# A change to a kernel

A Trainium2 kernel in raw Bass. Each change is traced through the code before it is run; then its result is given, and at the end why.

## The inputs

From the reference program:

~~~python
D_MODEL = 1024
BATCH = 1
SEQ = 128
DEPTH = 2
DEC_BATCH = 1
DEC_SEQ = 512
PAST_LEN = 128
GRID_W = 64
N_DIR = 2
N_ADA = 6
RMS_EPS = 1e-6
N_A_LAYERS = (DEPTH + 1) // 2
N_B_LAYERS = DEPTH // 2
A_HEADS = 8
A_DK = D_MODEL // 16
A_DV = D_MODEL // A_HEADS
A_CHUNK = 64
A_QK = A_HEADS * A_DK
A_V = A_HEADS * A_DV
A_COLS = 2 * A_QK + 2 * A_V + 2 * N_DIR * A_HEADS
B_HEAD_DIM = 64
B_HEADS = D_MODEL // B_HEAD_DIM
B_LORA_W = 64
B_LORA_A = 64
B_LORA_G = 128
B_DECAY_SCALE = 0.606531
B_LN_EPS = 64e-5
D_FF = 128 * ((8 * D_MODEL // 3 + 127) // 128)
N_EXPERTS = 8
TOP_K = 2
D_FF_EXPERT = D_FF // 2
kernel_name = 'bidir_mlstm_rwkv7_prefix_diffusion_step'
~~~

The reference program's inputs, by name, type and shape:

~~~text
x_prompt: float32 [1, 128, 1024]
x_sample: float32 [1, 512, 1024]
state_mlstm_C: float32 [1, 1, 2, 8, 64, 128]
state_mlstm_n: float32 [1, 1, 2, 8, 64]
state_mlstm_m: float32 [1, 1, 2, 8]
state_rwkv_S: float32 [1, 1, 2, 16, 64, 64]
c: float32 [1, 1024]
c_ctx: float32 [1024]
w_ada: float32 [2, 1024, 6144]
b_ada: float32 [2, 6144]
g_norm1: float32 [2, 1024]
g_norm2: float32 [2, 1024]
w_m_in: float32 [1, 1024, 3104]
b_m_in: float32 [1, 3104]
g_m_head: float32 [1, 1024]
w_m_out: float32 [1, 1024, 1024]
mu_rwkv: float32 [1, 6, 1024]
w_rkv: float32 [1, 3, 1024, 1024]
w_decay0: float32 [1, 2, 1024]
w_decay1: float32 [1, 2, 1024, 64]
w_decay2: float32 [1, 2, 64, 1024]
w_iclr0: float32 [1, 2, 1024]
w_iclr1: float32 [1, 2, 1024, 64]
w_iclr2: float32 [1, 2, 64, 1024]
w_gate1: float32 [1, 1024, 128]
w_gate2: float32 [1, 128, 1024]
k_k: float32 [1, 1024]
k_a: float32 [1, 1024]
r_k: float32 [1, 16, 64]
g_ln_x: float32 [1, 1024]
b_ln_x: float32 [1, 1024]
w_rwkv_out: float32 [1, 1024, 1024]
w_ff_gu: float32 [1, 1024, 5632]
w_ff_down: float32 [1, 2816, 1024]
w_router: float32 [1, 1024, 8]
b_router: float32 [1, 8]
w_exp_gu: float32 [1, 8, 1024, 2816]
w_exp_down: float32 [1, 8, 1408, 1024]
g_final: float32 [1024]
~~~

## The kernel

This version passes the check below. Parts that the changes do not touch are left out, as marked.

~~~python
from contextlib import ExitStack
import numpy as np
import concourse.bass as bass
from concourse import mybir
F32 = mybir.dt.float32
ALU = mybir.AluOpType
ACT = mybir.ActivationFunctionType
AX = mybir.AxisListType
P = 128
D = 1024
KT = D // P
LAT, CTX = 512, 128
# ... lines 13 to 16 left out
AH, DK, DV = 8, 64, 128
CH = TOK // P
BH, HD = 16, 64
# ... lines 20 to 22 left out
DFF = 2816
FT = DFF // P
NE = 8
ET = DFF // 2 // P
IN_TILES = 26
CAP = 192
# ... lines 29 to 34 stand in the diff
_at = 0
for _name, _w in (("ident", 128), ("ones", 128), ("headones", 128), ("headmean", 128), ("center", 128),
# ... lines 37 to 41 left out
VEC = {}
# ... lines 43 to 48 left out
N_VEC = _at
class Steps:
    def __init__(self, sem, names):
        self.sem, self.names, self.at = sem, names, {n: k + 1 for k, n in enumerate(names)}
        assert len(self.at) == len(names)
# ... lines 54 to 58 left out
    def wait(self, eng, name, lap=0):
        eng.wait_ge(self.sem, lap * len(self.names) + self.at[name])
# ... lines 61 to 157 left out
def build(nc, A):
    with ExitStack() as ctx:
# ... lines 160 to 166 left out
        vec = sb("vec", [P, N_VEC])
        wrouter = sb("wrouter", [P, KT, NE])
        scond = sb("scond", [P, KT, 32])
# ... lines 170 to 174 left out
        NA = 34560
        arena = sb("arena", [P, NA])
        PS = ctx.enter_context(nc.psum_tensor("PS", [P, 8, 512], F32))
        psf = PS[:].rearrange("p b n -> p (b n)")
        def cst(name, rows=slice(0, P)):
            a, w = CONST[name]
            return const[rows, a:a + w]
# ... lines 182 to 212 left out
        r.at = vaug_at + ADA_SLOTS * KT * 256 + 2 * 256
# ... lines 214 to 242 left out
        ada_region = arena[:, vaug_at:vaug_at + ADA_SLOTS * KT * 256 + 2 * 256]
# ... lines 244 to 249 stand in the diff
        hid_f = r(FT, TOK)
        sums_at = r.at
        ff_t = [r(KT // 2, HT) for _ in range(3)]
# ... lines 253 to 258 stand in the diff
        S1d, S2d, S4d = (r(FT // 2, P) for _ in range(3))
# ... lines 260 to 264 left out
        MA = r(UNITS, 2, HD)
        kbt_at = r.at
        KBt = r(UNITS, 2, HD)
        la_at = r.at
        LA = r(UNITS, 2, HD)
# ... lines 270 to 272 left out
        QM = r(UNITS, 2, HD)
        St = r(UNITS, HD)
        rkv1 = r(3, TOK)
        split = r.at
# ... lines 277 to 305 left out
        def eyes(i):
            return cst("eye64").unsqueeze(1).unsqueeze(1).to_broadcast([P, 2, len(PAIRS[i][0]), HD])
# ... lines 308 to 314 left out
        assert r.at <= split, (r.at, split)
        rkv_t = blocks(arena[:, r.at:], 3)
        assert r.at + 3 * KT // 2 * HT <= split + 3 * TOK
        r = Region()
        hn2 = r(KT, TOK)
        rout_t, rout_u = blocks(arena[:, 10 * TOK:], 3), rows4(arena[:, 16 * TOK:])
# ... lines 321 to 327 left out
        routed = r.at
# ... lines 329 to 331 left out
        r.at = routed
# ... lines 333 to 336 left out
        xe = r(KT, CAP)
# ... lines 338 to 343 stand in the diff
        slots_in, placed = sem("slots_in"), sem("placed")
# ... lines 345 to 348 left out
        ada_slab_ready = [sem(f"ada_slab_ready{k}") for k in range(ADA_SLOTS)]
        ada_slab1_ready = sem("ada_slab1_ready")
        ada_used, ada_copied, ada_t, ada_done = sem("ada_used"), sem("ada_copied"), sem("ada_t"), sem("ada_done")
# ... lines 352 to 354 left out
        norm_sq, norm_sum, norm_std = sem("norm_sq"), sem("norm_sum"), sem("norm_std")
# ... lines 356 to 373 left out
        mpe, mact, mdve, mpool = (Steps(sem(f"mlstm_{n}"), s) for n, s in zip(("pe", "act", "dve", "pool"), mlstm_steps()))
# ... lines 375 to 409 left out
        base, after = {}, []
        for name, slab_tiles in (("ada", [2] * 48), ("in", [2] * 13), ("mout", [2] * 4), ("ff", [2] * FT), ("ffd", [1] * 8),
                                 ("rkv", [2] * 12), ("lora", [2, 1]), ("rout", [2] * 4), ("moe", [2] * 15 * NE)):
            base[name] = after[-1] if after else 0
# ... lines 414 to 420 stand in the diff
            eng.wait_ge(slab_ready[n % RING], 16 * (n // RING + 1))
# ... lines 422 to 433 left out
        def ffd_slab(n):
            return ring[:, (FFD0 + n) % RING, :].rearrange("p (a kt n) -> p a kt n", a=2, kt=FT // 2)
# ... lines 436 to 439 left out
        def stream(sp, dram, first, count, width):
            n0 = slab_n["sp"]
            def load(k, slot):
                src = dram[k + first] if isinstance(k, int) else dram[bass.ds(k + first, 1)].rearrange("a p n -> p (a n)")
                sp.dma_start(ring[:, slot, 0:width], src).then_inc(slab_ready[slot], 16)
            need = lambda n: after[n - RING] if n >= RING else 0
            k = 0
            while k < count:
                rest = (count - k) // RING
                step = {need(n0 + k + RING * i + u) - need(n0 + k + RING * (i - 1) + u)
                        for i in range(1, rest) for u in range(RING)}
                if rest > 1 and len(step) == 1 and need(n0 + k) > 0:
                    grow = step.pop()
                    with sp.Fori(0, rest) as i:
                        for u in range(RING):
                            sp.wait_ge(tiles_done, i * grow + need(n0 + k + u))
                            load(i * RING + (k + u), (n0 + k + u) % RING)
                    k += rest * RING
                else:
                    if need(n0 + k):
                        sp.wait_ge(tiles_done, need(n0 + k))
                    load(k, (n0 + k) % RING)
                    k += 1
            slab_n["sp"] += count
# ... lines 464 to 473 left out
        def mm_tile(pe, a, w, src, kt_n, last_wait=None, each=None):
            for kt in range(kt_n):
# ... lines 476 to 479 left out
                for lo, hi in HALVES:
                    m = pe.matmul(acc(a)[:, lo:hi], w(kt), src(kt, lo, hi), start=kt == 0, stop=kt == kt_n - 1)
# ... lines 482 to 484 left out
        def _(sp):
            k8 = A["k8"]
            W8 = KT * 256
            def ada_load(g):
# ... lines 489 to 494 stand in the diff
            sp.dma_start(x[:], A["x"]).then_inc(loaded, 16)
# ... lines 496 to 502 left out
            sp.wait_ge(ada_used, 1)
            ada_load(2)
            sp.dma_start(wrouter[:], A["wrouter"]).then_inc(wrouter_in, 16)
            for k in range(IN_SLABS):
                if k + RING < IN_SLABS:
# ... lines 508 to 514 stand in the diff
            mdve.wait(sp, "m11")
            sp.dma_start(A["m_out"][0:32], gf[0:32, TOK - 1:TOK], allow_slow_non_contiguous=True).then_inc(out_done, 16)
# ... lines 517 to 519 left out
            in_dve.wait(sp, "C22", IN_SLABS - 1)
            in_act.wait(sp, "c1", IN_SLABS - 1)
# ... lines 522 to 532 stand in the diff
            stream(sp, k8, 99, 2, W8)
            sp.wait_ge(zero_stored, 16 * 4)
# ... lines 535 to 552 left out
            for j in range(KT):
# ... lines 554 to 556 left out
                else:
                    last_dve.wait(sp, "yg", KT - 2)
                    stream(sp, k8, 101, 1, W8)
# ... lines 560 to 562 left out
                if j + 2 < KT:
                    rkv_load(j + 2)
# ... lines 565 to 571 stand in the diff
                for k in range(per):
                    slot = (n0 + k) % RING
                    sp.wait_ge(tiles_done, e * 30 + after[n0 + k - RING])
                    if k < ET:
                        src = k8[bass.ds(e * ET + (105 + k), 1)].rearrange("a p n -> p (a n)")
                        w = W8
                    else:
                        src = A["exd"][bass.ds(e * 4 + (k - ET), 1)].rearrange("a p n -> p (a n)")
                        w = SLAB
                    sp.dma_start(ring[:, slot, 0:w], src).then_inc(slab_ready[slot], 16)
# ... lines 582 to 586 left out
        def _(pool):
            pool.wait_ge(loaded, 32)
            mpool.done(pool.memset(glow[0:64], 1.0), "ones")
            for d in range(2):
                rows = slice(32 * d, 32 * d + 32)
                heads = cst("ident")[rows, 32 * d:32 * d + AH].unsqueeze(2).to_broadcast([32, AH, 64])
# ... lines 593 to 596 left out
            def one_hot_rows(d):
                rows = cst("ident")[bot, 64 + d * 32:64 + d * 32 + AH]
                return pool.tensor_copy(ng[bot, d], rows.unsqueeze(2).to_broadcast([64, AH, P]))
            def spread(n):
                d, c = MGRP[n]
                pick = cst("ident")[0:64, d * 32:d * 32 + AH].unsqueeze(2).to_broadcast([64, AH, P])
                return pool.tensor_tensor(ng[0:64, d], pick, negG[0:64, c * P:(c + 1) * P].unsqueeze(1).to_broadcast([64, AH, P]), ALU.mult)
            def weigh_k(n):
                d, c = MGRP[n]
                return pool.tensor_tensor(kw[:, n % 2].rearrange("p (h k) -> p h k", h=AH), ktok[:, c].rearrange("p (h k) -> p h k", h=AH),
                                          colw[:, c, 0, d * 32:d * 32 + AH].unsqueeze(2).to_broadcast([P, AH, DK]), ALU.mult)
# ... lines 608 to 614 left out
            mpool.wait(pool, "hot1")
            mdve.wait(pool, "negG")
# ... lines 617 to 623 stand in the diff
            mdve.wait(pool, "cols1")
            mdve.wait(pool, "T14")
            mpool.done(weigh_k(0), "kw0")
            mpool.done(weigh_k(1), "kw1")
            for u in range(NU):
# ... lines 629 to 640 left out
                if hf == 0 and n - 2 in SECOND:
                    mact.wait(pool, f"rs{n - 2}")
                    hh = rows_of_heads(n - 2)
                    mpool.done(pool.tensor_tensor(hh, hh, ms[:, MGRP[n - 2][1]].unsqueeze(2).to_broadcast([P, AH, DV]), ALU.mult), f"hn{n - 2}")
            mdve.wait(pool, f"h{NU - 1}")
# ... lines 646 to 651 stand in the diff
                pool.dma_start(A["rows"].rearrange("(q p a) n -> q p (a n)", p=P, a=3)[q], zeros).then_inc(zero_stored, 16)
            pool.wait_ge(zero_stored, 16 * 4)
            for j in range(KT):
                off = lambda lv, n: cst("off")[:, OFF[lv] * HD:(OFF[lv] + 1) * HD].unsqueeze(1).to_broadcast([P, n, HD])
                off2 = cst("off")[:, 0:HD].unsqueeze(1).unsqueeze(1)
# ... lines 657 to 659 left out
                for i in range(3):
                    gram_dve.wait(pool, f"GB{i}", j)
                    masks.done(pool.tensor_tensor(of_pair(LTm[:, 0], i), of_pair(LA[:, :, 0], i), off2.to_broadcast([P, 2, len(PAIRS[i][0]), HD]), ALU.mult), f"off2{i}")
# ... lines 663 to 676 left out
            with pool.If(1 - dense):
                def rows(k, c):
                    return bass.IndirectOffsetOnAxis(ap=rows_i[:, k * CH + c:k * CH + c + 1].bitcast(mybir.dt.uint32), axis=0)
# ... lines 680 to 689 left out
        def _(pe):
# ... lines 691 to 702 left out
            def ada_group(group, bank):
                slab = ada_slab1 if group == 1 else ada_slab
                for q in range(4):
                    if group == 1:
                        pe.wait_ge(ada_slab1_ready, 64)
                    else:
                        pe.wait_ge(ada_slab_ready[q], 16 * max(group, 1))
                for kt in range(KT):
                    for q in range(4):
                        m = pe.matmul(PS[32 * q:32 * q + 32, bank, 0:256], scond[:, kt, :], slab[q][:, kt, :], start=kt == 0, stop=kt == KT - 1)
                m.then_inc(ada_used, 1)
            def ada_columns(group, bank):
                pe.wait_ge(ada_copied, group + 1)
# ... lines 716 to 721 stand in the diff
            ada_columns(1, 3)
# ... lines 723 to 730 left out
            def one_of_seven(name, k, n, src, tok, sums, each=None):
# ... lines 732 to 739 left out
                rhs = {"P1": src[:, 0:4, LO], "P2": src[:, 4:8, LO], "P3": src[:, 4:8, HI], "P5": tok[0], "P4": tok[2],
                       "P6": tok[1], "P7": src[:, 0:4, HI]}[name]
# ... lines 742 to 753 left out
            def normed(n, name, first):
                at = {"P1": 0, "P2": 4}.get(name)
                if not first or at is None:
                    return None
                return lambda i: pe.wait_ge(norm_done, 16 * n + 2 * (at + i) + 2)
# ... lines 759 to 765 left out
            for k in range(IN_SLABS):
                in_slab(k)
                g = ada_after(k)
                if g:
                    if g > 2:
                        pe.wait_ge(ada_done, g - 1)
# ... lines 772 to 784 stand in the diff
                src = (ws_r, gi)[kind]
                m = pe.transpose(PS[:, 6 + n // 8, (n % 8) * 64:(n % 8) * 64 + 64], src[0:64, c * P:(c + 1) * P],
                                 cst("ident", slice(0, 64))[:, 0:64])
# ... lines 788 to 799 left out
            for n, (c, kind) in enumerate(VK):
                if n >= 4:
                    (mdve if VK[n - 4][1] == "k" else mact).wait(pe, f"T{n - 4}")
                src = {"v0": v_[:, 0:4], "v1": v_[:, 4:8], "k": k_}[kind]
                for t in range(4):
                    m = pe.transpose(PS[:, n % 4, t * P:(t + 1) * P], src[:, t, c * P:(c + 1) * P], cst("ident"))
# ... lines 806 to 873 left out
            for k, n in enumerate(SECOND):
# ... lines 875 to 882 left out
                for h in range(AH):
                    m = pe.transpose(psf[:, (k % 3) * 1024 + h * P:(k % 3) * 1024 + (h + 1) * P], hs_t[:, c, h * DV:(h + 1) * DV], cst("ident"))
                mpe.done(m, f"hT{n}")
            mdve.wait(pe, "mo9")
            for k in range(4):
# ... lines 888 to 894 stand in the diff
                    if k == 0:
# ... lines 896 to 901 stand in the diff
            def ffd_bank_free(p, name):
                i = 7 * p + PRODUCTS.index(name) - 6
                if i < 0:
                    ffg_dve.wait(pe, KEPT_BY[SEVEN[7 + i]], FT - 1)
# ... lines 906 to 909 left out
            for p in range(4):
                w1, w2, first = ffd_slab(2 * p), ffd_slab(2 * p + 1), p == 0
                slab_wait(pe, FFD0 + 2 * p)
                if first:
                    ffg_dve.wait(pe, "h0", FT - 2)
                ffd_bank_free(p, "P1")
                ffd_pe.done(product(ffd_bank(p, "P1"), w1[:, 0], hid_pair[:, :, 0, LO], half_k), "P1")
                if first:
                    ffg_dve.wait(pe, "h0", FT - 1)
# ... lines 919 to 1226 left out
                    ro_pe.done(one_of_seven(name, k, RO0 + k, gk, rout_t, ro_sums), name)
# ... lines 1228 to 1233 stand in the diff
                for lo, hi in HALVES:
                    m = pe.matmul(psf[0:NE, lo:hi], wrouter[:, kt, :], hn2[:, kt, lo:hi], start=kt == 0, stop=kt == KT - 1)
            m.then_inc(logits_rows, 1)
            def token_major(n):
# ... lines 1238 to 1240 left out
                for t in range(4):
                    m = pe.transpose(PS[:, 3 + n % 5, t * P:(t + 1) * P], hn2[:, half * 4 + t, c * P:(c + 1) * P], cst("ident"))
                m.then_inc(hnt_t, 1)
            token_major(0)
            pe.wait_ge(logits_copied, 1)
            for c in range(CH):
                m = pe.transpose(PS[:, 2, c * NE:(c + 1) * NE], logit_rows[0:NE, c * P:(c + 1) * P], cst("ident", slice(0, NE))[:, 0:NE])
            m.then_inc(logits_full, 1)
            for n in range(1, 5):
                token_major(n)
            pe.wait_ge(onehot_ready, 1)
            oh = one_hot.rearrange("p c e -> p (c e)")
            pe.matmul(PS[:, 0, 0:CH * NE], cst("strict0"), oh, start=True, stop=False)
            for back in range(1, CH):
                pe.matmul(PS[:, 0, back * NE:CH * NE], cst("ones"), oh[:, 0:(CH - back) * NE], start=False, stop=back == CH - 1)
# ... lines 1256 to 1261 stand in the diff
            pe.wait_ge(placed, 1)
            for i in range(4):
                for t in range(2):
                    kt = 2 * i + t
                    for c in range(CH):
                        m = pe.matmul(PS[:, (1, 2, 6, 7)[i], t * 256:t * 256 + CAP], hnt[:, c, kt * P:(kt + 1) * P], place[:, c],
# ... lines 1268 to 1273 stand in the diff
                pe.wait_ge(hnt_ready, 2 * CH)
                pe.wait_ge(comb_ready, 1)
                for e in range(NE):
                    pe.wait_ge(free["cb"], e + 1)
                    for c in range(CH):
                        m = pe.matmul(acc(e % 3)[:, c * P:(c + 1) * P], comb_w[:, c, e:e + 1].to_broadcast([P, P]), cst("ident"),
# ... lines 1280 to 1317 left out
            with pe.Else():
# ... lines 1319 to 1358 left out
                with pe.Fori(1, NE) as e:
                    pe.wait_ge(xg_in, e * 32 + 32)
                    for i in range(4):
                        if i == 2:
                            pe.wait_ge(yo_dve, e * 2 + 2)
                        for t in range(2):
                            b0 = t * 256
# ... lines 1366 to 1378 left out
                for c in range(CH):
                    pe.wait_ge(combine, 2 * c + 2)
                    for half in range(2):
                        if c > 1:
                            pe.wait_ge(outs_used, 2 * (c - 2) + half + 1)
                        for t in range(4):
                            m = pe.transpose(out_bank(c, half)[:, t], hnt[:, c, (4 * half + t) * P:(4 * half + t + 1) * P], cst("ident"))
# ... lines 1386 to 1390 left out
        def _(act):
            def norm_a(n, buf, done=None, at=0):
                for kt in range(KT):
                    if done:
                        act.wait_ge(done, at + kt + 1)
                    act.activation(buf[:, kt], x[:, kt], ACT.Square).then_inc(norm_sq, 1)
                norm_root(n)
            def norm_root(n):
# ... lines 1399 to 1401 left out
                act.activation(rstd[:], rstd[:], ACT.Exp, scale=-0.5).then_inc(norm_std, 1)
            act.wait_ge(vec_in, 16)
            act.wait_ge(cond_zero, 1)
            act.activation(scond[:, :, 0:2], vcol("cond", 0, 2 * KT).rearrange("p (a b) -> p a b", b=2), ACT.Silu).then_inc(cond_ready, 1)
            act.wait_ge(loaded, 32)
            norm_a(0, hn)
            def copy_rows(group, bank):
                act.wait_ge(ada_used, group + 1)
                if group > 1:
                    act.wait_ge(ada_t, group - 1)
# ... lines 1412 to 1417 stand in the diff
                    for s, (lo, hi) in enumerate(HALVES):
# ... lines 1419 to 1445 left out
            def finish_in(k):
                for n in (2 * k, 2 * k + 1):
                    in_dve.wait(act, "C22" if n % 2 else "C12", k)
                    if n < 18:
                        act.activation(z[:, n], z[:, n], ACT.Copy, scale=DK ** -0.5).then_inc(in_fin, 1)
# ... lines 1451 to 1496 left out
            def residual_laps(n, buf, pe_steps, act_steps, dve_steps, u, tiles):
                for k in range(4):
# ... lines 1499 to 1501 left out
                    act_steps.done(act.activation(u[0], seven_bank(k, "P1"), ACT.Copy), "c1")
# ... lines 1503 to 1507 left out
            norm_root(1)
# ... lines 1509 to 1514 stand in the diff
                if k:
                    ffg_dve.wait(act, "U2", k - 1)
                ffg_act.done(act.activation(ff_u[0], seven_bank(k, "P1"), ACT.Copy), "c1")
# ... lines 1518 to 1521 left out
            for p in range(4):
# ... lines 1523 to 1525 left out
                ffd_act.done(act.activation(c1d, ffd_bank(p, "P1"), ACT.Copy), "c1")
# ... lines 1527 to 1537 left out
            for k in range(12):
# ... lines 1539 to 1541 left out
                rk_act.done(act.activation(rkv_u[0], seven_bank(k, "P1"), ACT.Copy), "c1")
# ... lines 1543 to 1579 left out
            def piece(j, n):
# ... lines 1581 to 1587 left out
                if kind == "V":
                    dst, src = Vt.rearrange("p (k r) n -> p r k n", r=2), PS[:, b:b + 2, 0:5 * HD].rearrange("p r (k n) -> p r k n", k=5)
                elif kind == "KB":
                    dst, src = of_pair(merged(KBt), i), bank_pair(b, i, P)
                else:
                    dst, src = of_pair(QM[:, :, int(kind == "MV")], i), bank_pair(b, i, HD)
# ... lines 1594 to 1622 left out
            for j in range(KT):
# ... lines 1624 to 1645 left out
                for i in range(3):
                    post_pe.wait(act, f"WU{i}", j)
                    post_act.done(act.activation(of_pair(merged(WU), i), bank_pair(2 * i, i, P), ACT.Copy, scale=-1.0), f"WU{i}")
# ... lines 1649 to 1664 left out
                    if nxt and n < len(PIECES):
                        piece(j + 1, n)
# ... lines 1667 to 1672 stand in the diff
            act.wait_ge(exp_in, 1)
            act.activation(e12, e12, ACT.Exp).then_inc(exp_done, 1)
            act.wait_ge(routes_ready, 1)
            dense = act.value_load(rows_i[0:1, 2 * CH:2 * CH + 1], min_val=0, max_val=1)
            with act.If(dense):
                credit(act, free["cb"], 3)
                for e in range(NE):
                    act.wait_ge(cb_full, e + 1)
                    act.activation(cb[:, e], acc(e % 3), ACT.Copy).then_inc(free["cb"], 1)
# ... lines 1682 to 1686 left out
            with act.Else():
                def rows_of(e, lo, hi):
                    if isinstance(e, int):
                        return A["rows"][e * CAP + lo:e * CAP + hi]
                    return A["rows"][bass.ds(e * CAP + lo, hi - lo)]
# ... lines 1692 to 1697 left out
                def expert(e, last):
                    for i in (0, 2):
                        act.wait_ge(xg_t, e * 4 + (i + 1))
                        src = PS[:, (1, 2, 6, 7)[i], :].rearrange("p (t n) -> p t n", t=2)[:, :, 0:CAP]
                        act.activation(xe[:, 2 * i:2 * i + 2], src, ACT.Copy).then_inc(xe_act, 1)
# ... lines 1703 to 1706 left out
                    for f in range(ET):
                        tile_done(act, "moe", e * 30 + (2 * f + 1))
                        act.activation(sge[:, f % 4], PS[:, f % 4, 0:CAP], ACT.Silu).then_inc(gate_done, 1)
                    for o in range(4):
                        tile_done(act, "moe", e * 30 + (2 * ET + 2 * o))
                        act.activation(yf[:, 2 * o], PS[:, 4, 0:CAP], ACT.Copy).then_inc(yf_act, 1)
                    for half in range(2):
# ... lines 1714 to 1716 left out
                        act.activation(yo[:, 0, half * 512:half * 512 + 512], PS[:, 4 + half, :], ACT.Copy).then_inc(yo_act, 1)
# ... lines 1718 to 1725 left out
                def first_row(c):
                    act.wait_ge(gathered[c], 32)
                    act.activation(hnt[:, c], hnt[:, c], ACT.Copy, scale=p1[:, c:c + 1]).then_inc(weighted, 1)
# ... lines 1729 to 1745 left out
        def _(dve):
# ... lines 1747 to 1756 left out
            def norm_v(n, buf):
                dve.wait_ge(norm_std, n + 1)
                for kt in range(KT):
                    dve.tensor_tensor(buf[:, kt], x[:, kt], rstd[:], ALU.mult).then_inc(norm_x, 1)
            dve.memset(scond[:].rearrange("p a b -> p (a b)"), 0.0).then_inc(cond_zero, 1)
# ... lines 1762 to 1861 left out
                    add_square(n, buf, 6)
# ... lines 1863 to 1874 stand in the diff
                link(dve.tensor_scalar(gs[:, la, w], mods[:, la, 3 * w + 1], 1.0, None, ALU.add))
                link(dve.tensor_tensor(gs[:, la, w], gs[:, la, w], g.unsqueeze(2).to_broadcast([P, KT, 2]), ALU.mult))
            for g in range(2):
                ada_columns(g, 2 + g)
            dve.wait_ge(ada_done, 2)
# ... lines 1880 to 1886 left out
            def gated_add(a, t, layer, kind):
                for s, (lo, hi) in enumerate(HALVES):
                    xs = x[:, t, lo:hi] if isinstance(t, int) else x[:, bass.ds(t, 1), lo:hi].rearrange("p a n -> p (a n)")
                    if isinstance(t, int):
                        ga = mods[:, layer, kind, t, s:s + 1]
                    else:
                        ga = mods[:].rearrange("p l k t s -> p (l k t s)")[:, bass.ds(t * 2 + ((layer * NADA + kind) * KT * 2 + s), 1)]
# ... lines 1894 to 1915 left out
            def gate_sums():
# ... lines 1917 to 1922 left out
                mdve.done(dve.tensor_tensor_scan(b_row[Z0], mr[Z0, 0:TOK], gf[Z0], 0.0, ALU.mult, ALU.add), "b0")
# ... lines 1924 to 1927 left out
            def gate_rows():
# ... lines 1929 to 1939 left out
                mp = mprev.unsqueeze(2)
# ... lines 1941 to 1945 left out
                mdve.done(dve.tensor_copy(gend.unsqueeze(2)[Z0], gch[Z0, :, P - 1:P]), "mprev5")
                mdve.done(dve.tensor_copy(gend.unsqueeze(2)[Z1], gch[Z1, :, 0:1]), "gend0")
                mdve.wait(dve, "gend0")
                mdve.done(dve.tensor_tensor(dec[R], mprev[R], gend[R], ALU.add), "gend1")
            in_pair(1, gate_sums)
# ... lines 1951 to 1957 stand in the diff
            cw = colw.rearrange("p c k r -> p (c k r)")
# ... lines 1959 to 1980 left out
            def masked_sum(u):
# ... lines 1982 to 1985 left out
                mdve.done(dve.tensor_tensor(Wt[:, u % 3], PS[:, 0, :].rearrange("p (i n) -> p i n", i=4),
                                            cst(f"neg{d}").unsqueeze(1).to_broadcast([P, 4, P]), ALU.add), f"mask{u}")
# ... lines 1988 to 2043 left out
            mdve.done(dve.tensor_tensor(rows_of_heads(9), rows_of_heads(9), ms[:, MGRP[9][1]].unsqueeze(2).to_broadcast([P, AH, DV]), ALU.mult), "hn9")
# ... lines 2045 to 2076 left out
            for k in range(FT):
# ... lines 2078 to 2081 left out
                if k + 1 < FT:
# ... lines 2083 to 2085 left out
                other_blocks(k, gate_f, hid_f[:, k], ff_u, ffg_pe, ffg_dve)
                for n, part in enumerate((LO, HI)):
# ... lines 2088 to 2093 stand in the diff
                fdt.done(dve.tensor_tensor(T1d[:, a:b], b12, b11, ALU.subtract), f"T1{g}")
                fdt.wait(dve, f"T1{g}")
# ... lines 2096 to 2099 left out
            bank = lambda name: ffd_bank(p, name)
            for p in range(4):
# ... lines 2102 to 2110 left out
                done("C11", add_gated(m1, 0, bank("P2"), 0, 5))
# ... lines 2112 to 2115 left out
                done("U2", dve.tensor_tensor(U2d, bank("P6"), c1d, ALU.add))
# ... lines 2117 to 2119 left out
                done("U3", dve.tensor_tensor(U3d, bank("P7"), U2d, ALU.add))
# ... lines 2121 to 2124 left out
                done("C21", add_gated(m2, 0, bank("P4"), 0, 5))
# ... lines 2126 to 2195 left out
            def log_decay(j, d):
# ... lines 2197 to 2203 left out
                src = T9 if d else T5
# ... lines 2205 to 2247 left out
            def piece(j, n):
# ... lines 2249 to 2254 left out
                src, dst = bank_pair(piece_bank(n), i, P), of_pair(merged(MA if kind == "GK" else LA), i)
# ... lines 2256 to 2282 left out
            for j in range(KT):
# ... lines 2284 to 2302 left out
                for i in range(3):
                    post_pe.wait(dve, f"PR{i}", j)
                    src = bank_pair((6, 0, 6)[i], i, P)
# ... lines 2306 to 2340 left out
            link(dve.tensor_tensor(lg, PS[:, 2, 0:CH * NE].rearrange("p (c e) -> p c e", c=CH),
                                   br.unsqueeze(1).to_broadcast([P, CH, NE]), ALU.add))
            wide_ = lambda a: a.unsqueeze(2).to_broadcast([P, CH, NE])
            def top(src, mx, oh):
                link(dve.tensor_reduce(mx, src, AX.X, ALU.max))
                link(dve.tensor_tensor(eq, src, wide_(mx), ALU.is_equal))
# ... lines 2347 to 2371 left out
            dve.wait_ge(slots_in, 16)
# ... lines 2373 to 2378 stand in the diff
            link(dve.tensor_tensor(p2, e12, p1, ALU.mult))
            dve.wait_ge(routes_ready, 1)
            dense = dve.value_load(rows_i[0:1, 2 * CH:2 * CH + 1], min_val=0, max_val=1)
            with dve.If(dense):
# ... lines 2383 to 2386 left out
                with dve.Fori(0, NE) as e:
                    for f in range(ET):
# ... lines 2389 to 2392 left out
                        dve.tensor_tensor(hid[:, f], hid[:, f], cb[:, bass.ds(e, 1)].rearrange("p a n -> p (a n)"),
# ... lines 2394 to 2400 left out
                dve.wait_ge(norm_std, 5)
# ... lines 2402 to 2407 left out
            with dve.Else():
                dve.sem_inc(pair_used, 1)
                credit(dve, yo_dve, 2)
                with dve.Fori(0, NE) as e:
                    for i in (1, 3):
                        dve.wait_ge(xg_t, e * 4 + (i + 1))
                        src = PS[:, (1, 2, 6, 7)[i], :].rearrange("p (t n) -> p t n", t=2)[:, :, 0:CAP]
                        dve.tensor_copy(xe[:, 2 * i:2 * i + 2], src).then_inc(xe_dve, 1)
                    for f in range(ET):
                        tile_done(dve, "moe", e * 30 + (2 * f + 1))
                        dve.wait_ge(gate_done, e * ET + (f + 1))
                        dve.tensor_tensor(hide[:, f], sge[:, f % 4], PS[:, f % 4, CAP:2 * CAP], ALU.mult).then_inc(pair_used, 1)
# ... lines 2420 to 2465 left out
def constants():
# ... lines 2467 to 2486 left out
    t = np.arange(TOK + 1)[None, :]
    put("reset", t % HD != 0)
    put("mreset", t % P != 0)
    s = np.ones(IN_TILES)
# ... lines 2491 to 2494 left out
    put("code", np.arange(NE, 0, -1))
    return c
def slab8(w):
    n = w.shape[1] // 256
    return w.reshape(KT, P, n, 256).transpose(2, 1, 0, 3).reshape(n, P, KT * 256)
def feat(v):
    return v.reshape(-1, P).T
def layout(i):
    a = {k: np.asarray(v) for k, v in i.items()}
    out = {}
    xs = np.concatenate([a["x_sample"][0], a["x_prompt"][0]])
    out["x"] = np.ascontiguousarray(xs.T.reshape(KT, P, TOK).transpose(1, 0, 2))
    win, bin_ = a["w_m_in"][0], a["b_m_in"][0]
    wi, bi = np.zeros((D, IN_TILES * P), np.float32), np.zeros(IN_TILES * P, np.float32)
    wi[:, 2 * P:], bi[2 * P:] = win[:, :3072], bin_[:3072]
    for kind in range(2):
        for d in range(2):
            src = 3072 + kind * 16 + d * AH
            dst = kind * P + d * 32
            wi[:, dst:dst + AH], bi[dst:dst + AH] = win[:, src:src + AH], bin_[src:src + AH]
    gu = a["w_ff_gu"][0].reshape(D, 2, FT, P).transpose(0, 2, 1, 3).reshape(D, 2 * DFF)
    rkv = a["w_rkv"][0].transpose(1, 0, 2).reshape(D, 12 * 256)
    lo = np.zeros((D, 512), np.float32)
    lo[:, 0:64], lo[:, 64:128] = a["w_decay1"][0, 0], a["w_decay1"][0, 1]
# ... lines 2519 to 2525 stand in the diff
    out["wrouter"] = np.ascontiguousarray(a["w_router"][0].reshape(KT, P, NE).transpose(1, 0, 2))
    l2 = np.stack([a["w_decay2"][0].reshape(P, D), a["w_iclr2"][0].reshape(P, D), a["w_gate2"][0]])
    out["l2"] = np.ascontiguousarray(l2.reshape(3, P, KT, P).transpose(2, 1, 0, 3))
    C0 = np.concatenate([a["state_mlstm_C"][0, 0], a["state_mlstm_n"][0, 0][..., None]], -1)
    out["C0"] = np.ascontiguousarray(C0.reshape(2, 4, 2, DK, DV + 1).transpose(2, 3, 0, 1, 4).reshape(P, 2, 4 * (DV + 1)))
    S = a["state_rwkv_S"][0, 0].reshape(2, KT, 2, HD, HD)
    S0 = np.ascontiguousarray(S.transpose(1, 2, 4, 0, 3).reshape(KT, P, 2, HD))
    out["S0"] = S0
    v = np.zeros((P, N_VEC), np.float32)
    def put(name, val):
        at, w = VEC[name]
        v[:, at:at + w] = val
    put("cond", np.stack([feat(a["c"][0]), feat(a["c_ctx"])], -1).reshape(P, 2 * KT))
# ... lines 2539 to 2544 left out
    at = VEC["m0"][0]
    v[0:AH, at], v[32:32 + AH, at] = a["state_mlstm_m"][0, 0, 0], a["state_mlstm_m"][0, 0, 1]
    out["vec"] = v
    out["const"] = constants()
    out["slots"] = np.ascontiguousarray(np.broadcast_to(np.arange(CAP, dtype=np.float32), (P, CAP)))
    return out
OUTS = {"y": (P, KT, TOK), "C_out": (P, 2, 4 * (DV + 1)), "m_out": (64, 1), "S_out": (KT, P, 2, HD)}
def restore(r):
    y = r["y"].transpose(1, 0, 2).reshape(D, TOK).T
    C = r["C_out"].reshape(2, DK, 2, 4, DV + 1).transpose(2, 3, 0, 1, 4).reshape(2, AH, DK, DV + 1)
    m = r["m_out"][:, 0].reshape(2, 32)[:, :AH]
    S = r["S_out"].reshape(KT, 2, HD, 2, HD).transpose(3, 0, 1, 4, 2)
# ... lines 2557 to 2559 left out
def declare(nc, arrays):
    A = {n: nc.dram_tensor(f"in_{n}", a.shape, F32, kind="ExternalInput").ap() for n, a in arrays.items()}
    A.update({n: nc.dram_tensor(n, s, F32, kind="ExternalOutput").ap() for n, s in OUTS.items()})
    A["rows"] = nc.dram_tensor("expert_rows", (NE * CAP, D), F32, kind="Internal").ap()
    A["rkv_s"] = nc.dram_tensor("rkv_s", (KT, P, 3, TOK), F32, kind="Internal").ap()
# ... lines 2565 to 2573 left out
~~~

## The check

Each version is built for the chip and then run in the instruction-level simulator with its race detector on. The run must end, and the outputs must be finite and agree with the reference within bounds. A version can fail by a data race, a semaphore race, a deadlock, NaN or inf, wrong values, a read of memory that it has not written, or a refusal by the build. The simulator fills memory that was never written with NaN and refuses most reads of bytes that still belong to an earlier tile. The race detector takes semaphore waits and drains, with what follows from them, as order. Queue order serves between TensorE's matmuls and transposes, except in the row-tile case below; on another engine it does not order a compute instruction's write after an earlier compute instruction's read, whatever the distance. It also counts as data races, when nothing orders them, two engines on one PSUM bank and 32-partition quadrant, reads included; two matmuls from different row tiles of one tiling mode into one bank and quadrant; and two Pool instructions in which different Q7 cores both read or both write the same 16 partitions, the cores being counted from each operand's start partition. A wait on an engine's compute instruction covers its earlier compute instructions. Most reads of SBUF or PSUM bytes last written under another tensor's name are refused, padding included.

## Change 1, to the kernel above

~~~diff
--- before.py
+++ after.py
@@ -29,6 +29,9 @@
 RING = 3
 ADA_SLOTS = 4
 IN_SLABS = 13
+EARLY = (0, 1, 2, 3, 4, 6, 7, 9, 10)
+LATE = (5, 8, 11)
+GROUPS = EARLY + LATE
 SLAB = 22 * P
 NEG = -1e30
 CONST = {}
@@ -244,6 +247,13 @@
         slab_of = lambda a, k: a[:, k * KT * 256:(k + 1) * KT * 256].rearrange("p (kt n) -> p kt n", kt=KT)
         ada_slab = [slab_of(ada_region, k) for k in range(ADA_SLOTS)]
         ada_slab1 = [slab_of(z[:, 13:26].rearrange("p a b -> p (a b)"), k) for k in range(ADA_SLOTS)]
+        late_at = {9: (25472, 27520, 29568, 31616), 10: (10240, 12288, 14336, 23040), 11: (12288, 14336, 16384, 18432)}
+        SPLIT_KT, split_at = 5, 33664
+        def late_tile(group, q, kt):
+            at = late_at[group][q] + kt * 256
+            if group == 10 and q == 3 and kt >= SPLIT_KT:
+                at = split_at + (kt - SPLIT_KT) * 256
+            return arena[:, at:at + 256]
         ada_rows = ada_region[:, ADA_SLOTS * KT * 256:][:, 0:2 * 256].rearrange("p (g n) -> p g n", g=2)
         r = Region()
         hn_f = r(KT, TOK)
@@ -253,6 +263,9 @@
         ff_u = [r(HT) for _ in range(4)]
         ff_s4 = r(4 * P)
         gate_f = r(TOK)
+        late_rows = {9: hid_f[:, FT - 2, 0:256], 10: hid_f[:, FT - 1, 0:256]}
+        late_bank = {9: PS[:, 7, 256:512], 10: PS[:, 6, 0:256], 11: PS[:, 1, 256:512]}
+        late_turned = {9: PS[:, 7, 0:256], 10: PS[:, 6, 256:512], 11: PS[:, 0, 256:512]}
         hid_pair = hid_f.rearrange("p (i a) n -> p i a n", a=2)
         r.at = sums_at
         T1d, T2d, T4d = (r(FT // 2, HT) for _ in range(3))
@@ -338,6 +351,7 @@
         hide = r(ET, CAP)
         yf = r(KT, CAP)
         sge = r(4, CAP)
+        late_rows[11] = sge.rearrange("p a b -> p (a b)")[:, 0:256]
         slots, place, where0 = r(CAP), r(CH, CAP), r(CH)
         rows_i = sb("rows_i", [P, 2 * CH + 1], mybir.dt.int32)
         vec_in, loaded, wrouter_in = sem("vec_in"), sem("loaded"), sem("wrouter_in")
@@ -414,7 +428,7 @@
             for t in slab_tiles:
                 after.append((after[-1] if after else 0) + t)
         def ada_after(k):
-            return None if k % 6 == 5 or k >= 12 else 2 + k // 6 * 5 + k % 6
+            return None if k % 6 == 5 or k >= 8 else 2 + k // 6 * 5 + k % 6
         IN0, MO0, FF0 = 48, 48 + IN_SLABS, 48 + IN_SLABS + 4
         FFD0, RK0, RO0 = FF0 + FT, FF0 + FT + 8, FF0 + FT + 8 + 12 + 2
         def slab_wait(eng, n):
@@ -489,6 +503,13 @@
                 for q in range(ADA_SLOTS):
                     slab, ready = (ada_slab1[q], ada_slab1_ready) if g == 1 else (ada_slab[q], ada_slab_ready[q])
                     sp.dma_start(slab.rearrange("p kt n -> p (kt n)"), k8[4 * g + q]).then_inc(ready, 16)
+            def late_load(g):
+                for q in range(ADA_SLOTS):
+                    a, whole = late_at[g][q], (g, q) != (10, 3)
+                    n = W8 if whole else SPLIT_KT * 256
+                    sp.dma_start(arena[:, a:a + n], k8[4 * g + q][:, 0:n]).then_inc(ada_slab_ready[q], 16)
+                    if not whole:
+                        sp.dma_start(arena[:, split_at:split_at + W8 - n], k8[4 * g + q][:, n:]).then_inc(ada_slab_ready[q], 16)
             def in_load(k):
                 sp.dma_start(ring[:, k % RING, 0:W8], k8[48 + k]).then_inc(slab_ready[k % RING], 16)
             sp.dma_start(vec[:], A["vec"]).then_inc(vec_in, 16)
@@ -508,7 +529,7 @@
                     tile_done(sp, "in", 2 * k + 1)
                     in_load(k + RING)
                 g = ada_after(k)
-                if g and g + 1 < 12:
+                if g and g + 1 < len(EARLY):
                     sp.wait_ge(ada_used, g + 1)
                     ada_load(g + 1)
             slab_n["sp"] += 48 + 13
@@ -522,11 +543,15 @@
             sp.dma_start(x[:], A["x"]).then_inc(x_back, 16)
             mpe.wait(sp, f"C{NU - 1}")
             mpool.wait(sp, f"add{NU - 1}")
-            stream(sp, k8, 61, 4, W8)
+            stream(sp, k8, 61, 3, W8)
             mdve.wait(sp, f"C{NU - 1}")
             sp.dma_start(A["C_out"], Cst[:, :, 1, :]).then_inc(out_done, 16)
+            mdve.wait(sp, "hn9")
+            late_load(9)
             sp.wait_ge(out_done, 48)
             credit(sp, states_out, 1)
+            late_load(10)
+            stream(sp, k8, 64, 1, W8)
             stream(sp, k8, 65, 22, W8)
             stream(sp, A["ffd"], 0, 8, SLAB)
             stream(sp, k8, 87, 12, W8)
@@ -565,7 +590,9 @@
             sp.wait_ge(st_out, 16 * KT)
             last_dve.wait(sp, "yg", KT - 1)
             sp.dma_start(slots, A["slots"]).then_inc(slots_in, 16)
-            stream(sp, k8, 102, 3, W8)
+            stream(sp, k8, 102, 2, W8)
+            late_load(11)
+            stream(sp, k8, 104, 1, W8)
             with sp.Fori(0, NE) as e:
                 n0 = slab_n["sp"]
                 per = 15
@@ -617,7 +644,7 @@
             mpool.done(spread(0), "ng0")
             mpool.done(spread(1), "ng1")
             mpool.wait(pool, "ng1")
-            pool.wait_ge(ada_used, 12)
+            pool.wait_ge(ada_used, len(EARLY))
             mpool.done(pool.memset(vaug[:, :, :, DV:DV + 1], 1.0), "vones")
             mpe.wait(pool, "T14")
             mpool.done(pool.memset(Cst[:, :, 1, :], 0.0), "czero")
@@ -646,6 +673,7 @@
             mpool.done(add_back(NU - 1), f"add{NU - 1}")
             zeros = arena[:, NA - 3 * D:NA]
             pool.wait_ge(norm_std, 2)
+            pool.wait_ge(ada_used, 11)
             pool.memset(zeros, 0.0).then_inc(zeroed, 1)
             pool.wait_ge(zeroed, 1)
             for q in range(NE * CAP // (3 * P)):
@@ -716,6 +744,18 @@
                 for h in range(2):
                     m = pe.transpose(PS[:, bank, h * P:(h + 1) * P], ada_rows[:, group % 2, h * P:(h + 1) * P], cst("ident"))
                 m.then_inc(ada_t, 1)
+            def late_group(group):
+                for q in range(4):
+                    pe.wait_ge(ada_slab_ready[q], 16 * (group + (q == 3 and group > 9)))
+                for kt in range(KT):
+                    for q in range(4):
+                        m = pe.matmul(late_bank[group][32 * q:32 * q + 32], scond[:, kt, :], late_tile(group, q, kt), start=kt == 0, stop=kt == KT - 1)
+                m.then_inc(ada_used, 1)
+            def late_columns(group):
+                pe.wait_ge(ada_copied, group + 1)
+                for h in range(2):
+                    m = pe.transpose(late_turned[group][:, h * P:(h + 1) * P], late_rows[group][:, h * P:(h + 1) * P], cst("ident"))
+                m.then_inc(ada_t, 1)
             ada_group(0, 0)
             ada_group(1, 1)
             ada_columns(0, 2)
@@ -772,13 +812,13 @@
                         ada_columns(g - 1, 7)
                         pe.wait_ge(ada_copied, g)
                     ada_group(g, 6)
-            pe.wait_ge(ada_done, 11)
-            ada_columns(11, 7)
+            pe.wait_ge(ada_done, len(EARLY) - 1)
+            ada_columns(len(EARLY) - 1, 7)
             slab_n["pe"] += 48 + 13
             in_act.wait(pe, "c1", IN_SLABS - 1)
             in_dve.wait(pe, "C22", IN_SLABS - 1)
             pe.wait_ge(in_fin, 4)
-            pe.wait_ge(ada_done, 12)
+            pe.wait_ge(ada_done, len(EARLY))
             mact.wait(pe, "dec")
             for n in range(10):
                 c, kind = n // 2, n % 2
@@ -888,7 +928,10 @@
                 for name in SEVEN[2:] if k == 0 else SEVEN:
                     mout_product(k, name)
             slab_n["pe"] += 4
+            late_group(9)
             norm(1)
+            pe.wait_ge(norm_std, 2)
+            late_group(10)
             for k in range(FT):
                 for name in SEVEN:
                     bank_free(k, name, ffg_act, ffg_dve, KEPT_BY)
@@ -896,6 +939,9 @@
                         tokens_wait(name, ffg_tok)
                     m = one_of_seven(name, k, FF0 + k, hn_f, ff_t, ffg_sums, normed(1, name, k == 0))
                     ffg_pe.done(m, name)
+                if k == 1:
+                    late_columns(9)
+                    late_columns(10)
             slab_n["pe"] += FT
             half_k = FT // 2
             part_of = lambda i: next(g for g, (a, b) in enumerate(FFD_PARTS) if a <= i < b)
@@ -1228,6 +1274,7 @@
             slab_n["pe"] += 4
             norm(3)
             ro_dve.wait(pe, "m2", 3)
+            late_group(11)
             pe.wait_ge(wrouter_in, 16)
             for kt in range(KT):
                 pe.wait_ge(norm_done, 48 + 2 * kt + 2)
@@ -1256,6 +1303,7 @@
             for c in range(CH):
                 m = pe.matmul(PS[:, 1, 0:NE], cst("ones"), one_hot[:, c], start=c == 0, stop=c == CH - 1)
             m.then_inc(counted, 1)
+            late_columns(11)
             for n in range(5, 2 * CH):
                 token_major(n)
             pe.wait_ge(hnt_ready, 2 * CH)
@@ -1268,6 +1316,7 @@
                                       start=c == 0, stop=c == CH - 1)
                 m.then_inc(xg_t, 1)
             n0 = slab_n["pe"]
+            pe.wait_ge(ada_done, len(GROUPS))
             pe.wait_ge(routes_ready, 1)
             dense = pe.value_load(rows_i[0:1, 2 * CH:2 * CH + 1], min_val=0, max_val=1)
             with pe.If(dense):
@@ -1412,6 +1461,9 @@
                 act.activation(ada_rows[:, group % 2], PS[:, bank, 0:256], ACT.Copy).then_inc(ada_copied, 1)
             copy_rows(0, 0)
             copy_rows(1, 1)
+            def copy_late(group):
+                act.wait_ge(ada_used, group + 1)
+                act.activation(late_rows[group], late_bank[group], ACT.Copy).then_inc(ada_copied, 1)
             def norm_b(n, buf, layer, which):
                 for kt in range(KT):
                     act.wait_ge(norm_x, 8 * n + kt + 1)
@@ -1509,6 +1561,8 @@
             act.wait_ge(states_out, 1)
             act.wait_ge(mods_ready, 2)
             norm_b(1, hn_f, 0, 1)
+            copy_late(9)
+            copy_late(10)
             halves = (slice(0, HT), slice(HT, TOK))
             for k in range(FT):
                 ffg_pe.wait(act, "P1", k)
@@ -1667,6 +1721,7 @@
             residual_laps(3, hn2, ro_pe, ro_act, ro_dve, rout_u, rout_tiles)
             norm_root(3)
             norm_b(3, hn2, 1, 1)
+            copy_late(11)
             for n in range(2 * CH):
                 act.wait_ge(hnt_t, n + 1)
                 act.activation(hnt[:, n // 2, (n % 2) * 512:(n % 2) * 512 + 512], PS[:, 3 + n % 5, :], ACT.Copy).then_inc(hnt_ready, 1)
@@ -1863,12 +1918,12 @@
             norm_v(0, hn)
             sums_ahead(IN0, 0, in_pe, in_sums)
             mf = mods[:].rearrange("p l k t s -> p (l k t) s")
-            def ada_columns(group, bank):
+            def ada_columns(group, bank=None):
                 dve.wait_ge(ada_t, group + 1)
-                src = PS[:, bank, 0:256].rearrange("p (h q r) -> p q h r", h=2, q=4)[:, :, :, 0:2]
+                src = (late_turned[group] if bank is None else PS[:, bank, 0:256]).rearrange("p (h q r) -> p q h r", h=2, q=4)[:, :, :, 0:2]
                 b0 = VEC["b_ada"][0]
-                out = mf[:, bass.ds(group * 8, 8), :].rearrange("p (q h) s -> p q h s", h=2)
-                b = vec[:, bass.ds(group * 8 + b0, 8)].rearrange("p (q h) -> p q h", h=2).unsqueeze(3).to_broadcast([P, 4, 2, 2])
+                out = mf[:, bass.ds(GROUPS[group] * 8, 8), :].rearrange("p (q h) s -> p q h s", h=2)
+                b = vec[:, bass.ds(GROUPS[group] * 8 + b0, 8)].rearrange("p (q h) -> p q h", h=2).unsqueeze(3).to_broadcast([P, 4, 2, 2])
                 dve.tensor_tensor(out, src, b, ALU.add).then_inc(ada_done, 1)
             def norm_scale(la, w):
                 g = vcol("gn1" if w == 0 else "gn2", la * KT, KT)
@@ -1951,7 +2006,7 @@
             in_pair(2, gate_rows)
             for k in range(3, IN_SLABS):
                 in_pair(k)
-            ada_columns(11, 7)
+            ada_columns(len(EARLY) - 1, 7)
             mact.wait(dve, "dec")
             mdve.done(dve.tensor_tensor(decx[R], cst("ident")[R, 0:64].unsqueeze(1).to_broadcast([64, CH, 64]),
                                         dec[R].unsqueeze(2).to_broadcast([64, CH, 64]), ALU.mult), "decx")
@@ -2088,6 +2143,10 @@
                     ffg_act.wait(dve, f"sg{n}", k)
                     ffg_dve.wait(dve, f"C2{n + 1}", k)
                     ffg_dve.done(dve.tensor_tensor(hid_f[:, k, part], hid_f[:, k, part], gate_f[:, part], ALU.mult), f"h{n}")
+                if k == 2:
+                    ada_columns(9)
+                    ada_columns(10)
+                    dve.wait_ge(ada_done, 11)
             ffg_dve.wait(dve, "h1", FT - 1)
             for g, (a, b) in enumerate(FFD_PARTS):
                 b11, b12, b21, b22 = (hid_pair[:, a:b, n // 2, (LO, HI)[n % 2]] for n in range(4))
@@ -2373,6 +2432,8 @@
             for c in range(CH):
                 i = dve.tensor_scalar(place[:, c], slots, where0[:, c:c + 1], None, ALU.is_equal)
             i.then_inc(placed, 1)
+            ada_columns(11)
+            dve.wait_ge(ada_done, 12)
             dve.wait_ge(exp_done, 1)
             link(dve.tensor_scalar(p1, e12, 1.0, None, ALU.add))
             link(dve.reciprocal(p1, p1))
@@ -2519,7 +2580,8 @@
     lo[:, 128:192], lo[:, 192:256] = a["w_iclr1"][0, 0], a["w_iclr1"][0, 1]
     lo[:, 256:384] = a["w_gate1"][0]
     eg = a["w_exp_gu"][0].reshape(NE, D, 2, ET, P).transpose(0, 1, 3, 2, 4).reshape(NE, D, 2 * ET * P)
-    out["k8"] = np.concatenate([slab8(a["w_ada"][0]), slab8(a["w_ada"][1]), slab8(wi), slab8(a["w_m_out"][0]), slab8(gu),
+    ada = np.concatenate([slab8(a["w_ada"][0]), slab8(a["w_ada"][1])])
+    out["k8"] = np.concatenate([ada[4 * np.array(GROUPS)[:, None] + np.arange(4)].reshape(48, P, KT * 256), slab8(wi), slab8(a["w_m_out"][0]), slab8(gu),
                                 slab8(rkv), slab8(lo), slab8(a["w_rwkv_out"][0])] + [slab8(eg[e]) for e in range(NE)])
     out["ffd"] = np.ascontiguousarray(a["w_ff_down"][0].reshape(FT // 2, 2, P, 4, 2, P)[:, :, :, :, ::-1].transpose(3, 4, 2, 1, 0, 5).reshape(8, P, SLAB))
     out["exd"] = np.ascontiguousarray(a["w_exp_down"][0].reshape(NE, ET, P, 4, 256).transpose(0, 3, 2, 1, 4).reshape(NE * 4, P, SLAB))
~~~

### Trace

1. Hunks in order.
- Constants: EARLY holds nine groups, LATE = (5, 8, 11), and GROUPS is the new order.
- Arena addresses: `late_at` for groups 9, 10 and 11, plus `split_at` 33664.
- `late_rows`: `hid_f` rows 20 and 21, and `sge`. `late_bank`: banks 7, 6 and 1. `late_turned`: banks 7, 6 and 0.
- `ada_after` stops at k = 8.
- SP: `late_load` increments `ada_slab_ready[q]`. The limit becomes 9, late loads are added, and the mout and rout streams are split.
- Pool: waits of 9 and 11 on `ada_used`.
- PE: `late_group` and `late_columns`, at mout, ff and the router, with a final wait for `ada_done` 12.
- ACT: `copy_late` at three places.
- DVE: `ada_columns` maps through GROUPS and is called for 8, 9, 10 and 11.
- Host: `k8` is permuted.

2. Early loop. `ada_after` gives k=0..4 → 2..6, 5 → None, 6 → 7, 7 → 8. SP loads g+1 for g=2..7, so groups 3..8. After the loop PE waits for `ada_done` 8, then turns group 8, and DVE runs `ada_columns(8, 7)`. The counts agree: `ada_used` reaches 9, which Pool waits for.

3. Permutation. `ada[4*GROUPS+arange(4)]` has shape [12,4,...] and is reshaped to 48. DVE writes `mf` at `GROUPS[group]*8`. Position 9 is group 5 (layer 0, kind 5), 10 is layer 1 kind 2, and 11 is layer 1 kind 5. The norms of layer 1 use groups 6, 7, 9 and 10, all early. Values map correctly.

4. Addresses. With TOK = 640, `hn_f` takes 0..5120, `hid_f` 5120..19200, `ff_t` 19200..23040, `ff_u` 23040..24320, `ff_s4` up to 24832 and `gate_f` up to 25472. Group 9 takes 25472..33664. Group 10 takes 10240..16384, then 1280 columns at 23040..24320 (exactly `ff_u`), then 768 at 33664..34432, inside NA 34560. Rows 20 and 21 of `hid_f` begin at 17920 and 18560, clear of 16384. ACT first writes `ff_u` after `ffg_pe` P1, which PE issues after `late_group(10)`. `hid_f[8]` is written later still. These overlaps are ordered.

5. Pool's `zeros` is 31488..34560 and overlaps group 9 and the split piece. `pool.wait_ge(ada_used, 11)` comes after both groups' matmuls. Closed. Which mLSTM tensors held those addresses before is in left-out lines.

6. Full counts on `ada_slab_ready[q]`. Group 0 gives 16 and groups 2..8 raise it to 128. Group 9 makes 144, and the wait is 16*9 = 144. Group 10 makes 160, or 176 for q=3 with its two DMAs; the waits are 160 and 176. Group 11 makes 176 and 192, waited as such. The totals are right.

7. Can the 144 be reached only by group 9? In the early loop each `ada_load(g + 1)` follows `sp.wait_ge(ada_used, g + 1)`, so the previous load had landed and been used. Group 1 has its own semaphore. In the new code SP runs `late_load(9)`, `sp.wait_ge(out_done, 48)`, `credit(sp, states_out, 1)`, `late_load(10)`. `out_done` counts the m_out and C_out stores, all issued before `late_load(9)`. The credit waits for nothing of group 9. So loads 9 and 10 for each q can be in flight together on one semaphore, starting at 128. For q=0, either the +16 of load 9 or the +16 of load 10 can take it to 144.

8. Does the common SP queue order them? The Trainium skill's "DMA: Bandwidth & Descriptors" says completion is not FIFO per issuing engine, and warns that two in-flight DMAs sharing a semaphore can satisfy a wait before the first has landed. PE's `pe.wait_ge(ada_slab_ready[q], 144)` in `late_group(9)` is such an intermediate wait. PE can also be far behind: it passes mout first, and slab 64 is streamed only after `late_load(10)`. Both loads are issued by then. This is a semaphore race on all four slots.

9. Group 10 to group 11: SP streams ff, rkv and rout in between under `tiles_done` waits, which PE can satisfy only after `late_group(10)`. Ordered. The two halves of q=3 are awaited by their full sum, 176. No fault there.

10. Banks 6 and 7. Group 9 ends in bank 7 before `norm(1)` in PE order, and `norm_std` 2 precedes group 10 in bank 6. ACT copies each before PE turns it, by `ada_copied` 10 and 11. Whether the last mout reader of bank 7 is finished before group 9 rests on left-out bank functions.

11. Group 11, bank 1. PE writes columns 256:512, then the logits `psf[0:NE, lo:hi]`. The second half, 512:640, is bank 1 on quadrant 0, taking HALVES as the 512/128 split. For kt=7 PE waits for `norm_done` 64. ACT, having given those increments in `norm_b(3)`, goes straight on to `copy_late(11)`, whose only wait is `ada_used` 12, already met. ACT's read of bank 1 and PE's last logit matmul have no order: a PSUM bank conflict.

12. Bank 0 likewise. After `m.then_inc(counted, 1)` DVE may read the prefix sums in bank 0, while `late_columns(11)` writes `PS[:, 0, 256:512]` after waiting only for `ada_copied` 12. This looks like a second conflict; the DVE reading lines are left out.

13. Deadlock? Slab 64 waits for tiles of slab 61, loaded before the late loads. `states_out` no longer waits on that. DVE's `ada_columns(9)` at k=2 needs PE's k=1 turn, which needs ACT copies placed before ff k=0. `copy_late(10)` needs `late_group(10)`, which needs `norm_std` 2 from ACT earlier. No cycle appears.

14. Weighing. The shared-semaphore fault of steps 7 and 8 is structural and is met at `late_group(9)`, long before the router's PSUM conflicts of steps 11 and 12. The forecast is a semaphore race first, with a data race on a PSUM bank as the close alternative should the detector let same-queue DMA increments through.

Verdict before the run: it fails with a semaphore race (chance of passing: 9 in 100).

### Result

The version failed with a data race.

~~~text
PsumBankConflict: PSUM bank conflict (core 0): Activation READ(PS) and the earlier PE WRITE(PS) both use PSUM bank 1, partitions 0-31, and nothing orders them: the earlier instruction is PE instruction #12217 and engine Activation is only synchronized with PE instructions through #12209.
Prior Instruction I-15420 :  PE Matmult out=[dt.float32@PS_set+512:[[4096, 8], [1, 128]]] in=[dt.float32@arena_set+2432:[[34560, 128], [1, 128]], dt.float32@wrouter_set+24:[[64, 128], [1, 8]]] start_tensor_calc=False stop_tensor_calc=False tile_size=(128, 32) tile_position=(0, 0) 
Current Instruction I-18692 : ACT Activation wait:S[ada_used]>=12 out=[dt.float32@arena_set+25636:[[34560, 128], [1, 256]]] in=[dt.float32@PS_set+768:[[4096, 128], [1, 256]], 0, 1, 0] func=ActivationFunctionType.Copy  update:S[ada_copied]++1
~~~

## Trying a fix

Step 11 found it. PE #12217 is the kt=3 logit matmul into columns 512:640, bank 1, quadrant 0; `copy_late(11)` reads columns 256:512 there, ordered only through #12209, `late_group(11)`'s last matmul. PE must await `ada_copied` 12 before logits. Steps 7 and 12 are mended too.

~~~diff
--- before.py
+++ after.py
@@ -551,4 +551,6 @@
             sp.wait_ge(out_done, 48)
             credit(sp, states_out, 1)
+            for q in range(ADA_SLOTS):
+                sp.wait_ge(ada_slab_ready[q], 16 * 9)
             late_load(10)
             stream(sp, k8, 64, 1, W8)
@@ -1276,4 +1278,5 @@
             ro_dve.wait(pe, "m2", 3)
             late_group(11)
+            pe.wait_ge(ada_copied, len(GROUPS))
             pe.wait_ge(wrouter_in, 16)
             for kt in range(KT):
@@ -1304,9 +1307,9 @@
                 m = pe.matmul(PS[:, 1, 0:NE], cst("ones"), one_hot[:, c], start=c == 0, stop=c == CH - 1)
             m.then_inc(counted, 1)
-            late_columns(11)
             for n in range(5, 2 * CH):
                 token_major(n)
             pe.wait_ge(hnt_ready, 2 * CH)
             pe.wait_ge(placed, 1)
+            late_columns(11)
             for i in range(4):
                 for t in range(2):
~~~

The new wait puts ACT's bank 1 read before every logit matmul. After `placed`, DVE has likely finished with the prefix sums, so the turn may use bank 0, and `ada_done` 12 guards PE's next writes there. SP's waits put load 10's increments after load 9's. No cycle shows: `norm_b(3)` needs no logits, and DVE raises `placed` before `ada_columns(11)`. The remaining risk is a hidden overlap of group 11's arena addresses with left-out tensors. Chance of passing: 80 in 100.

The patched version passed the check.

The run confirms that the three edits together pass; it proves no single hunk, and the patched version was not run on a chip. The wait for `ada_copied` cures the conflict, but gives up the overlap of the logits with `norm_b(3)`, since the copy follows that norm. Moving `late_columns(11)` rests on a guess, marked likely, at left-out DVE lines. The waits on SP mend an order that the failing run never reported.

## Why change 1 failed

The rule is one bank and quadrant for one engine at a time, reads included and even at disjoint columns. It comes from the check and from the Trainium skill's PSUM page, which says that a chip raises `PSUM_COLLISION` and that colliding reads return wrong data, so overlap there does harm. Before the change ACT had no read of bank 1 at this point: after `norm_b(3)` its next PSUM reads were the token-major banks, 3 to 7.

The trace in hindsight. Step 11 found the reported conflict, bank, engines and missing order included; it illustrated it with kt = 7 where the message names kt = 3. The forecast failed in steps 8 and 14. Step 7's reading, that loads 9 and 10 can be in flight together on one semaphore, holds. Step 8 declared "This is a semaphore race on all four slots", overlooking that PE, which passes mout first, has by then waited for slab 64, loaded on the same queue after both late loads. The failing run went past `late_group(9)` to the router copy without naming it. Step 14 put the conflict second, though the check names PSUM bank sharing outright. For a chip the warning stands where PE has no such wait: group 10's early increments could then fill group 9's count. The patched version shuts that out, because SP waits for 144 before `late_load(10)`, so those increments come after the ones that PE's wait counts. Its pass therefore does not test step 8. Step 12's second conflict was named by no run, and the moved turn removes it only if DVE's bank 0 reads end before `placed`, which is likely.

To carry over. When a late matmul group borrows spare columns of a PSUM bank, check that PE's writes and the copy out are each ordered, in one direction or the other, against every other engine's accesses to that bank and quadrant. A wait for an intermediate count on a shared semaphore is safe when the next load's increments come after that wait, or after the increments that it counts.
